# A change to a kernel

A Trainium2 kernel in Tile. Each change is traced through the code before it is run; then its result is given, and at the end why.

## The inputs

From the reference program:

~~~python
D_MODEL = 1024
BATCH = 1
SEQ = 2048
DEPTH = 1
CHUNK = 64
SSD_HEADS = 16
SSD_HEAD_DIM = 64
SSD_INNER = SSD_HEADS * SSD_HEAD_DIM
SSD_GROUPS = 2
SSD_STATE = 128
SSD_CONV = 4
SSD_SCAN_CHUNK = CHUNK
CONV_DIM = SSD_INNER + 2 * SSD_GROUPS * SSD_STATE
SB_HEADS = 16
SB_HEAD_DIM = 64
SB_INNER = SB_HEADS * SB_HEAD_DIM
SB_BLOCK = 128
N_BRANCH = 2
IN_SIZES = (SSD_INNER, CONV_DIM, SSD_HEADS, SB_INNER, SB_INNER, SB_INNER, SB_INNER, N_BRANCH * D_MODEL)
IN_COLS = sum(IN_SIZES)
EPS = 1e-6
kernel_name = "hybrid_ssd_stickbreaking_gated_block"
_drawn_inputs = setup_inputs
def setup_inputs(seed: int = 0) -> dict:
    key = jax.random.key(seed)
    ks = jax.random.split(key, 16)
    f32 = jnp.float32
    x = jax.random.normal(ks[0], (BATCH, SEQ, D_MODEL), f32)
    norm_pre = 1.0 + 0.05 * jax.random.normal(ks[1], (DEPTH, D_MODEL), f32)
    w_in = jax.random.normal(ks[2], (DEPTH, D_MODEL, IN_COLS), f32) * D_MODEL ** -0.5
    b_gate = 0.02 * jax.random.normal(ks[3], (DEPTH, N_BRANCH * D_MODEL), f32)
    conv_w = jax.random.normal(ks[4], (DEPTH, SSD_CONV, CONV_DIM), f32) * SSD_CONV ** -0.5
    conv_b = 0.02 * jax.random.normal(ks[5], (DEPTH, CONV_DIM), f32)
    u = jax.random.uniform(ks[6], (DEPTH, SSD_HEADS), f32)
    dt0 = jnp.exp(u * (math.log(0.1) - math.log(0.001)) + math.log(0.001))
    dt_bias = dt0 + jnp.log(-jnp.expm1(-dt0))
    a_log = jnp.log(jax.random.uniform(ks[7], (DEPTH, SSD_HEADS), f32, 1.0, 16.0))
    d_skip = 1.0 + 0.05 * jax.random.normal(ks[8], (DEPTH, SSD_HEADS), f32)
    ssd_norm = 1.0 + 0.05 * jax.random.normal(ks[9], (DEPTH, SSD_INNER), f32)
    w_ssd_proj = jax.random.normal(ks[10], (DEPTH, SSD_INNER, D_MODEL), f32) * SSD_INNER ** -0.5
    w_sb_proj = jax.random.normal(ks[11], (DEPTH, SB_INNER, D_MODEL), f32) * SB_INNER ** -0.5
    w_out = jax.random.normal(ks[12], (DEPTH, D_MODEL, D_MODEL), f32) * D_MODEL ** -0.5
    norm_post = 1.0 + 0.05 * jax.random.normal(ks[13], (DEPTH, D_MODEL), f32)
    return {"x": x, "norm_pre": norm_pre, "w_in": w_in, "b_gate": b_gate,
            "conv_w": conv_w, "conv_b": conv_b, "dt_bias": dt_bias, "a_log": a_log,
            "d_skip": d_skip, "ssd_norm": ssd_norm, "w_ssd_proj": w_ssd_proj,
            "w_sb_proj": w_sb_proj, "w_out": w_out, "norm_post": norm_post}
def setup_inputs(seed=0):
    import zlib
    import numpy as np
    out = dict(_drawn_inputs(seed))
    spreads = {}
    factors = {'b_gate': 8.0, 'conv_b': 2.862, 'd_skip': 3.058}
    for name, (base, spread) in spreads.items():
        noise = np.random.default_rng([zlib.crc32(name.encode()), seed]).standard_normal(out[name].shape)
        drawn = base * np.exp(spread * noise) if base else spread * noise
        out[name] = __import__('jax').numpy.asarray(drawn.astype(out[name].dtype))
    for name, factor in factors.items():
        out[name] = (out[name] * factor).astype(out[name].dtype)
    return out
~~~

## The kernel

This version passes the check below.

~~~python
import heapq
from contextlib import ExitStack
import concourse.bass as bass
import concourse.tile as tile
from concourse import mybir
from concourse._compat import with_exitstack
from concourse.masks import make_identity
F32 = mybir.dt.float32
F32R = mybir.dt.float32r
BF16 = mybir.dt.bfloat16
I32 = mybir.dt.int32
AF = mybir.ActivationFunctionType
ALU = mybir.AluOpType
PSUM = bass.MemoryType.PSUM
DRAM = bass.MemoryType.DRAM
P = 128
D = 1024
KT = D // P
TB = 512
HEADS = 16
HD = 64
EPS = 1e-6
WARM = 24
FW = (0.8, 0.9, 1.0, 1.0, 1.1, 1.2)
COL_Z = 0
COL_X = 1024
COL_B = 2048
COL_C = 2304
COL_DT = 2560
COL_Q = 2576
COL_K = 3600
COL_V = 4624
COL_ZSB = 5648
COL_G = 6672
ROW_NP = 0
ROW_BG = 8
ROW_CW = 24
ROW_CB = 72
ROW_SN = 84
NROW = 92
@with_exitstack
def hybrid_kernel(ctx, tc, x, norm_pre, w_in, b_gate, conv_w, conv_b, dt_bias, a_log, d_skip,
                  ssd_norm, w_ssd_proj, w_sb_proj, w_out, norm_post, out, dbg=None):
    nc = tc.nc
    L = x.shape[1]
    NTB = L // TB
    NCH = L // P
    CPB = TB // P
    x, w_in, out = x[0], w_in[0], out[0]
    w_ssd, w_sb, w_o = w_ssd_proj[0], w_sb_proj[0], w_out[0]
    last_pe = [None]
    def chain(i):
        if last_pe[0] is not None:
            tc.add_manual_dep(
                i.ins, last_pe[0].ins.name,
                mybir.DependencyInfo(mybir.DependencyClass.NoSync, mybir.DependencyReason.DATA),
                reason="order of the tensor engine")
        last_pe[0] = i
    def matmul(*a, **k):
        chain(nc.tensor.matmul(*a, **k))
    def transpose(*a):
        chain(nc.tensor.transpose(*a))
    def opened(*a, **k):
        cm = tc.tile_pool(*a, **k)
        return cm.__enter__(), lambda: cm.__exit__(None, None, None)
    cst = ctx.enter_context(tc.tile_pool(name="cst", bufs=1))
    drp = ctx.enter_context(tc.tile_pool(name="drp", bufs=1, space=DRAM))
    pp, close_pp = opened(name="pp", bufs=2, space=PSUM)
    ident = cst.tile([P, P], F32, name="ident")
    make_identity(nc, ident)
    tri = cst.tile([P, P], F32, name="tri")
    nc.gpsimd.memset(tri, 1.0)
    nc.gpsimd.affine_select(out=tri, in_=tri, compare_op=ALU.is_ge, fill=0.0, base=0,
                            pattern=[[1, P]], channel_multiplier=-1)
    ones = cst.tile([P, P], F32, name="ones")
    nc.vector.memset(ones, 1.0)
    pv = cst.tile([P, NROW], F32, name="pv")
    dsk = cst.tile([P, HEADS // 2], F32, name="dsk")
    def newton_rsqrt(v, y, t):
        nc.vector.tensor_single_scalar(t.bitcast(I32), v.bitcast(I32), 1, op=ALU.logical_shift_right)
        nc.vector.tensor_scalar(y.bitcast(I32), t.bitcast(I32), -1.0, 1597463007.0,
                                op0=ALU.mult, op1=ALU.add)
        for _ in range(3):
            nc.vector.tensor_mul(t, y, y)
            nc.vector.scalar_tensor_tensor(t, t, -0.5, v, op0=ALU.mult, op1=ALU.mult)
            nc.vector.scalar_tensor_tensor(y, t, 1.5, y, op0=ALU.add, op1=ALU.mult)
    kst = [drp.tile([P, L], F32, name=f"kst{h}") for h in range(HEADS)]
    qst = [drp.tile([P, L], F32, name=f"qst{h}") for h in range(HEADS)]
    vst = [drp.tile([L, 4, P], F32, name=f"vst{i}") for i in range(HEADS // 4)]
    csd = drp.tile([HEADS, L], F32, name="csd")
    ytd = [drp.tile([D, TB], F32, name=f"ytd{t}") for t in range(NTB)]
    otd = [drp.tile([D, TB], F32, name=f"otd{t}") for t in range(NTB)]
    zsd = [drp.tile([D, TB], F32, name=f"zsd{t}") for t in range(NTB)]
    gtd = [drp.tile([2 * D, TB], F32, name=f"gtd{t}") for t in range(NTB)]
    hp, close_hp = opened(name="hp", bufs=8)
    def big(dtype, name):
        return hp.tile([P, KT, TB], dtype, name=name, tag="h", bufs=8)
    hh, hl = [], []
    KH = KT // 2
    def prep_w(pool, bufs, src, col0, eng=None):
        hi, lo = [], []
        for half in range(2):
            raw = pool.tile([P, KH, P], F32, name="wraw", tag="wraw", bufs=2)
            nc.sync.dma_start(
                raw, src[half * KH * P:(half + 1) * KH * P, col0:col0 + P].rearrange("(k p) c -> p k c", p=P))
            h = pool.tile([P, KH, P], F32R, name="whi", tag="whi", bufs=bufs)
            nc.scalar.copy(h, raw)
            l = pool.tile([P, KH, P], F32R, name="wlo", tag="wlo", bufs=bufs)
            (eng or nc.vector).tensor_tensor(l, raw, h.bitcast(F32), op=ALU.subtract)
            hi.append(h)
            lo.append(l)
        return hi, lo
    def product(ps, w, sh, sl):
        hi, lo = w
        for k in range(KT):
            wh, wl = hi[k // KH][:, k % KH, :], lo[k // KH][:, k % KH, :]
            matmul(ps, wh, sh[:, k, :], start=(k == 0), stop=False)
            yield
            matmul(ps, wh, sl[:, k, :], start=False, stop=False)
            yield
            matmul(ps, wl, sh[:, k, :], start=False, stop=(k == KT - 1))
            yield
    def proj(w, tb, done):
        ps = pp.tile([P, TB], F32, name="proj", tag="pp")
        yield from product(ps, w, hh[tb], hl[tb])
        done(ps)
    clock = [0, 0]
    events = []
    def later(delay, fn):
        clock[1] += 1
        heapq.heappush(events, (clock[0] + delay, clock[1], fn))
    def run(gen):
        for _ in gen:
            clock[0] += 1
            while events and events[0][0] <= clock[0]:
                heapq.heappop(events)[2]()
    def flush():
        while events:
            heapq.heappop(events)[2]()
    def stage_qk(i, tb, hlt):
        c0 = COL_DT + i * P
        r = max(0, COL_Q - c0)
        while r < P:
            ch = c0 + r - COL_Q
            dst, ch = (qst, ch) if ch < D else (kst, ch - D)
            head, d0 = ch // HD, ch % HD
            n = min(HD - d0, P - r)
            dr = dst[head].rearrange("(s d) t -> d s t", s=2)
            nc.sync.dma_start(dr[d0:d0 + n, :, tb * TB:(tb + 1) * TB], hlt[r:r + n].bitcast(F32))
            r += n
    def done_qk(pool, i, tb, nb=2):
        def done(ps):
            hlt = pool.tile([P, 2, TB], F32R, name="hlt", tag="hlt", bufs=nb)
            nc.scalar.copy(hlt[:, 0, :], ps)
            nc.vector.tensor_sub(hlt[:, 1, :], ps, hlt[:, 0, :].bitcast(F32))
            stage_qk(i, tb, hlt)
        return done
    def done_z(j, tb):
        def done(ps):
            z = gz.tile([P, TB], F32, name="zb", tag="gz", bufs=2)
            nc.scalar.activation(z, ps, AF.Sigmoid)
            nc.vector.tensor_mul(z, z, ps)
            nc.sync.dma_start(zsd[tb][j * P:(j + 1) * P, :], z)
        return done
    def done_g(j, tb):
        def done(ps):
            z = gz.tile([P, TB], F32, name="zb", tag="gz", bufs=2)
            nc.scalar.activation(z, ps, AF.Sigmoid, bias=pv[:, ROW_BG + j:ROW_BG + j + 1])
            nc.sync.dma_start(gtd[tb][j * P:(j + 1) * P, :], z)
        return done
    wa, close_wa = opened(name="wa", bufs=2)
    WA = 4
    gz, close_gz = opened(name="gz", bufs=2)
    def prep_a(col0, eng=None):
        return prep_w(wa, WA, w_in, col0, eng)
    scn, close_scn = opened(name="sc", bufs=1)
    dtn = scn.tile([P, HEADS, NCH], F32, name="dtn")
    csn = scn.tile([P, HEADS, NCH], F32, name="csn")
    dec = scn.tile([P, HEADS, NCH], F32, name="dec")
    el = scn.tile([P, HEADS, NCH], F32, name="el")
    ev, close_ev = opened(name="ev", bufs=2)
    with tc.tile_pool(name="p0", bufs=2) as p0, tc.tile_pool(name="p0p", bufs=1, space=PSUM) as p0p:
        def load_x(tb):
            ts = []
            for c in range(CPB):
                xt = p0.tile([P, D], F32, name="xt", tag="xt", bufs=8)
                nc.sync.dma_start(xt, x[(tb * CPB + c) * P:(tb * CPB + c + 1) * P, :])
                ts.append(xt)
            return ts
        nc.scalar.square(pv[:, 0:1], ones[:, 0:1])
        xs0 = load_x(0)
        pvr = p0.tile([NROW, P], F32, name="pvr", bufs=1)
        nc.scalar.dma_start(pvr[ROW_NP:ROW_NP + 8], norm_pre.rearrange("o (r c) -> (o r) c", c=P))
        nc.scalar.dma_start(pvr[ROW_BG:ROW_BG + 16], b_gate.rearrange("o (r c) -> (o r) c", c=P))
        nc.scalar.dma_start(pvr[ROW_CW:ROW_CW + 48], conv_w.rearrange("o i (r c) -> (o i r) c", c=P))
        nc.scalar.dma_start(pvr[ROW_CB:ROW_CB + 12], conv_b.rearrange("o (r c) -> (o r) c", c=P))
        nc.scalar.dma_start(pvr[ROW_SN:ROW_SN + 8], ssd_norm.rearrange("o (r c) -> (o r) c", c=P))
        warm = p0p.tile([P, TB], F32, name="warm", tag="xtp", bufs=3)
        for _ in range(WARM):
            matmul(warm[:, :P], ones, ones, start=True, stop=True)
        def per_head(t):
            return t.unsqueeze(2).to_broadcast([P, HEADS, NCH])
        dps = p0p.tile([P, NCH, HEADS], F32, name="dps", tag="dps", bufs=1)
        def done_dt(tb):
            stage = done_qk(ev, 0, tb)
            def done(ps):
                dtr = p0.tile([HEADS, TB], F32, name="dtr", tag="dtr", bufs=2)
                nc.vector.tensor_copy(dtr, ps[:HEADS])
                stage(ps)
                def tr():
                    for c in range(CPB):
                        transpose(dps[:, tb * CPB + c, :], dtr[:, c * P:(c + 1) * P], ident[:HEADS, :HEADS])
                later(12, tr)
            return done
        def normalize(xs):
            for c0 in range(0, CPB, 2):
                ss, v, r, t = (p0.tile([P, 2], F32, name=n, tag=n, bufs=4) for n in ("ss", "v", "r", "t"))
                for c in range(2):
                    sq = p0.tile([P, D], F32, name="sq", tag="sq", bufs=1)
                    nc.scalar.activation(sq, xs[c0 + c], AF.Square, accum_out=ss[:, c:c + 1])
                with tc.high_priority():
                    nc.vector.tensor_scalar(v, ss, 1.0 / D, EPS, op0=ALU.mult, op1=ALU.add)
                    newton_rsqrt(v, r, t)
                for c in range(2):
                    nc.vector.tensor_scalar_mul(xs[c0 + c], xs[c0 + c], r[:, c:c + 1])
        def turn(tb, xs, k):
            ps = p0p.tile([P, TB], F32, name="xtp", tag="xtp", bufs=3)
            for c in range(CPB):
                transpose(ps[:, c * P:(c + 1) * P], xs[c][:, k * P:(k + 1) * P], ident)
            g = pv[:, ROW_NP + k:ROW_NP + k + 1]
            nc.scalar.mul(hh[tb][:, k, :], ps, g)
            nc.vector.scalar_tensor_tensor(hl[tb][:, k, :], ps, g, hh[tb][:, k, :].bitcast(F32),
                                           op0=ALU.mult, op1=ALU.subtract)
        hh += [big(F32R, f"hh{tb}") for tb in range(NTB)]
        hl += [big(F32R, f"hl{tb}") for tb in range(NTB)]
        normalize(xs0)
        w0 = prep_a(COL_DT, nc.gpsimd)
        pvp = pp.tile([P, TB], F32, name="pvp", tag="pp")
        transpose(pvp[:, :NROW], pvr, ident[:NROW, :NROW])
        nc.vector.tensor_copy(pv, pvp[:, :NROW])
        dsk_r = p0.tile([P, HEADS], F32, name="dsk_r", bufs=1)
        nc.sync.dma_start(dsk_r, d_skip.to_broadcast([P, HEADS]))
        dsk_v = dsk_r.rearrange("p (j two) -> p j two", two=2)
        nc.vector.tensor_copy(dsk[0:HD], dsk_v[0:HD, :, 0])
        nc.vector.tensor_copy(dsk[HD:P], dsk_v[HD:P, :, 1])
        bias = p0.tile([P, HEADS], F32, name="bias", bufs=1)
        nc.sync.dma_start(bias, dt_bias.to_broadcast([P, HEADS]))
        arow = p0.tile([P, HEADS], F32, name="arow", bufs=1)
        nc.sync.dma_start(arow, a_log.to_broadcast([P, HEADS]))
        nc.scalar.activation(arow, arow, AF.Exp)
        nc.vector.tensor_scalar_mul(arow, arow, -1.0)
        for k in range(KT):
            turn(0, xs0, k)
        w1 = prep_a(COL_DT + P)
        for tb in range(NTB):
            if tb + 1 < NTB:
                xs = load_x(tb + 1)
                normalize(xs)
                for k in range(KT):
                    later(6 + 5 * k, lambda tb=tb, xs=xs, k=k: turn(tb + 1, xs, k))
            run(proj(w0, tb, done_dt(tb)))
            run(proj(w1, tb, done_qk(ev, 1, tb)))
        w8 = prep_a(COL_DT + 8 * P)
        def softplus():
            shp = [P, HEADS, NCH]
            def tmp(name):
                return p0.tile(shp, F32, name=name, tag=name, bufs=1)
            xr, e, z, z2, pl, adt = (tmp(n) for n in ("xr", "e", "z", "z2", "pl", "adt"))
            nc.vector.tensor_tensor(xr, dps.rearrange("p c h -> p h c"), per_head(bias), op=ALU.add)
            nc.vector.scalar_tensor_tensor(e, xr, -1.0, xr, op0=ALU.mult, op1=ALU.max)
            nc.scalar.activation(e, e, AF.Exp, scale=-1.0)
            nc.vector.tensor_scalar_add(z, e, 2.0)
            nc.vector.reciprocal(z, z)
            nc.vector.tensor_mul(z, z, e)
            nc.vector.tensor_mul(z2, z, z)
            nc.vector.tensor_scalar_mul(pl, z2, 1.0 / 19.0)
            for n in range(17, 1, -2):
                nc.vector.scalar_tensor_tensor(pl, pl, 1.0 / n, z2, op0=ALU.add, op1=ALU.mult)
            nc.vector.scalar_tensor_tensor(pl, pl, 1.0, z, op0=ALU.add, op1=ALU.mult)
            nc.vector.tensor_scalar_max(xr, xr, 0.0)
            nc.vector.scalar_tensor_tensor(dtn, pl, 2.0, xr, op0=ALU.mult, op1=ALU.add)
            nc.vector.tensor_tensor(adt, dtn, per_head(arow), op=ALU.mult)
            return adt
        HC = HEADS * NCH
        csf = csn.rearrange("p h c -> p (h c)")
        def cumulate(adt):
            adf = adt.rearrange("p h c -> p (h c)")
            csp = p0p.tile([P, HC], F32, name="csp", tag="csp", bufs=1)
            matmul(csp, tri, adf, start=True, stop=True)
            ttp = p0p.tile([P, HC], F32, name="ttp", tag="ttp", bufs=1)
            matmul(ttp, ones, adf, start=True, stop=True)
            nc.scalar.copy(csf, csp)
            nc.scalar.activation(el.rearrange("p h c -> p (h c)"), ttp, AF.Exp)
            df = dec.rearrange("p h c -> p (h c)")
            nc.vector.tensor_sub(df, ttp, csf)
            nc.scalar.activation(df, df, AF.Exp)
        def cumulated():
            csv = csd.rearrange("h (c t) -> (h c) t", t=P)
            for r0 in range(0, HC, P):
                n = min(P, HC - r0)
                tp = p0p.tile([P, P], F32, name="cstp", tag="xtp", bufs=3)
                transpose(tp[:n], csf[:, r0:r0 + n], ident)
                ct = p0.tile([P, P], F32, name="cst_t", tag="ct", bufs=2)
                nc.vector.tensor_copy(ct[:n], tp[:n])
                nc.sync.dma_start(csv[r0:r0 + n], ct[:n])
        def chain_dt():
            adt = softplus()
            later(36, lambda: cumulate(adt))
            later(50, cumulated)
        later(14, chain_dt)
        for tb in range(NTB):
            run(proj(w8, tb, done_qk(ev, 8, tb)))
            if tb == 0:
                w9 = prep_a(COL_DT + 9 * P)
        flush()
    VW = 256
    vch = [(COL_V - 16, 16 + VW)] + [(COL_V + i * VW, VW) for i in range(1, 4)]
    with tc.tile_pool(name="va", bufs=2) as va, tc.tile_pool(name="vp", bufs=2, space=PSUM) as vp:
        kn = va.tile([P, NCH, 16], F32, name="kn", bufs=1)
        def prep_v(i):
            c0, cw = vch[i]
            vh, vl = [], []
            for k in range(KT):
                raw = va.tile([P, cw], F32, name="vraw", tag="vraw", bufs=4)
                nc.sync.dma_start(raw, w_in[k * P:(k + 1) * P, c0:c0 + cw])
                h = va.tile([P, cw], F32R, name="vhi", tag="vhi", bufs=12)
                nc.scalar.copy(h, raw)
                l = va.tile([P, cw], F32R, name="vlo", tag="vlo", bufs=12)
                nc.vector.tensor_sub(l, raw, h.bitcast(F32))
                vh.append(h)
                vl.append(l)
            return vh, vl
        def unit_v(i, c, wv):
            c0, cw = vch[i]
            vh, vl = wv
            off = cw - VW
            tb, o = c // CPB, (c % CPB) * P
            ps = vp.tile([P, TB], F32, name="vps", tag="vps", bufs=3)
            for k in range(KT):
                xh, xl = hh[tb][:, k, o:o + P], hl[tb][:, k, o:o + P]
                matmul(ps[:, :cw], xh, vh[k], start=(k == 0), stop=False)
                yield
                matmul(ps[:, :cw], xh, vl[k], start=False, stop=False)
                yield
                matmul(ps[:, :cw], xl, vh[k], start=False, stop=(k == KT - 1))
                yield
            if off:
                nc.vector.tensor_copy(kn[:, c, :], ps[:, :16])
            v = va.tile([P, 4, 2, HD], F32R, name="vt", tag="vt", bufs=3)
            src = ps[:, off:cw].rearrange("p (h d) -> p h d", d=HD)
            nc.scalar.copy(v[:, :, 0, :], src)
            nc.vector.tensor_sub(v[:, :, 1, :], src, v[:, :, 0, :].bitcast(F32))
            nc.sync.dma_start(vst[i][c * P:(c + 1) * P], v.bitcast(F32).rearrange("p h s d -> p h (s d)"))
        def last_k():
            knf = kn.rearrange("p c d -> p (c d)")
            kd = kst[HEADS - 1].rearrange("(s d) t -> d s t", s=2)
            for r0 in range(0, NCH * 16, P):
                n = min(P, NCH * 16 - r0)
                tp = vp.tile([P, P], F32, name="ktp", tag="ktp")
                transpose(tp[:n], knf[:, r0:r0 + n], ident)
                kt = va.tile([P, 2, P], F32R, name="kt", tag="kt")
                nc.scalar.copy(kt[:n, 0, :], tp[:n])
                nc.vector.tensor_sub(kt[:n, 1, :], tp[:n], kt[:n, 0, :].bitcast(F32))
                for c in range(n // 16):
                    t0 = (r0 // 16 + c) * P
                    nc.sync.dma_start(kd[HD - 16:HD, :, t0:t0 + P], kt[c * 16:(c + 1) * 16].bitcast(F32))
        wv = prep_v(0)
        for tb in range(NTB):
            run(proj(w9, tb, done_qk(ev, 9, tb)))
        for i in range(len(vch)):
            for c in range(NCH):
                if c == max(0, NCH - 6) and i + 1 < len(vch):
                    nxt = prep_v(i + 1)
                run(unit_v(i, c, wv))
            if i == 0:
                later(20, last_k)
            if i + 1 < len(vch):
                wv = nxt
        wb = prep_a(COL_B)
        flush()
    close_ev()
    sa, close_sa = opened(name="sa", bufs=1)
    sp, close_sp = opened(name="sp", bufs=1, space=PSUM)
    def chunked(t):
        return t.rearrange("p (c q) -> p c q", q=P)
    halo = {}
    def conv(ps, tb, ct, tag, bufs):
        xp = sa.tile([P, TB + 4], F32, name="xp", tag="xp", bufs=2)
        nc.scalar.copy(xp[:, 3:TB + 3], ps)
        if tb == 0:
            nc.vector.memset(xp[:, 0:3], 0.0)
        else:
            nc.vector.tensor_copy(xp[:, 0:3], halo[ct][:, TB:TB + 3])
        halo[ct] = xp
        acc = sa.tile([P, TB], F32, name="acc", tag="acc", bufs=1)
        nc.vector.tensor_scalar_mul(acc, xp[:, 0:TB], pv[:, ROW_CW + ct:ROW_CW + ct + 1])
        for i in range(1, 4):
            col = ROW_CW + 12 * i + ct
            nc.vector.scalar_tensor_tensor(acc, xp[:, i:i + TB], pv[:, col:col + 1], acc,
                                           op0=ALU.mult, op1=ALU.add)
        cb = pv[:, ROW_CB + ct:ROW_CB + ct + 1]
        o = sa.tile([P, TB], F32, name=tag, tag=tag, bufs=bufs)
        nc.scalar.activation(o, acc, AF.Sigmoid, bias=cb)
        nc.vector.scalar_tensor_tensor(o, acc, cb, o, op0=ALU.add, op1=ALU.mult)
        return o
    ZB = 3
    state = {}
    def tr4(dst, src):
        for c in range(CPB):
            transpose(dst[:, c * P:(c + 1) * P], src[:, c * P:(c + 1) * P], ident)
    def ssd(j, tb, xT, z, bn, sc, cT):
        hs = slice(2 * j, 2 * j + 2)
        cs = slice(tb * CPB, (tb + 1) * CPB)
        box = {}
        def tok(t):
            return t[:, hs, cs].rearrange("p h c -> p c h").unsqueeze(3).to_broadcast([P, CPB, 2, HD])
        def heads(t):
            return t.rearrange("p (c h d) -> p c h d", h=2, d=HD)
        def natural():
            ps = sp.tile([P, TB], F32, name="xnp", tag="tr", bufs=2)
            tr4(ps, xT)
            xd = box["xd"] = sa.tile([P, TB], F32, name="xd", tag="xd", bufs=2)
            nc.vector.tensor_tensor(heads(xd), heads(ps), tok(dtn), op=ALU.mult)
            xe = box["xe"] = sa.tile([P, TB], F32, name="xe", tag="xe", bufs=1)
            nc.gpsimd.tensor_tensor(heads(xe), heads(xd), tok(dec), op=ALU.mult)
        def decays():
            box["at"], box["ce"] = [], []
            for h in range(2):
                hd = 2 * j + h
                cb = sa.tile([P, TB], F32, name="csb", tag="csb", bufs=2)
                nc.sync.dma_start(cb, csd[hd:hd + 1, tb * TB:(tb + 1) * TB].to_broadcast([P, TB]))
                dl = sa.tile([P, TB], F32, name="dl", tag="dl", bufs=2)
                for c in range(CPB):
                    nc.vector.tensor_scalar(dl[:, c * P:(c + 1) * P], cb[:, c * P:(c + 1) * P],
                                            csn[:, hd, tb * CPB + c:tb * CPB + c + 1], 0.0,
                                            op0=ALU.subtract, op1=ALU.min)
                nc.scalar.activation(dl, dl, AF.Exp)
                nc.vector.tensor_mul(dl, dl, sc[tb])
                nc.scalar.activation(cb, cb, AF.Exp)
                nc.vector.tensor_mul(cb, cb, cT[tb])
                box["at"].append(dl)
                box["ce"].append(cb)
        def states():
            xe = box["xe"]
            stp = sp.tile([P, TB], F32, name="stp", tag="st", bufs=2)
            for c in range(CPB):
                matmul(stp[:, c * P:(c + 1) * P], bn[tb][:, c * P:(c + 1) * P],
                       xe[:, c * P:(c + 1) * P], start=True, stop=True)
            S = box["S"] = sa.tile([P, CPB + 1, P], F32, name="S", tag="S", bufs=2)
            if tb == 0:
                nc.vector.memset(S[:, 0, :], 0.0)
            else:
                nc.vector.tensor_copy(S[:, 0, :], state[j][:, CPB, :])
            for c in range(CPB):
                for h in range(2):
                    d = slice(h * HD, (h + 1) * HD)
                    nc.vector.scalar_tensor_tensor(
                        S[:, c + 1, d], S[:, c, d], el[:, 2 * j + h, tb * CPB + c:tb * CPB + c + 1],
                        stp[:, c * P + h * HD:c * P + (h + 1) * HD], op0=ALU.mult, op1=ALU.add)
            state[j] = S
        def output(c0, c1):
            if c0 == 0:
                box["yp"] = sp.tile([P, TB], F32, name="yp", tag="y", bufs=2)
            yp, xd, S = box["yp"], box["xd"], box["S"]
            for c in range(c0, c1):
                cols = slice(c * P, (c + 1) * P)
                for step in range(2):
                    for h in range(2):
                        dst = yp[h * HD:(h + 1) * HD, cols]
                        xc = slice(c * P + h * HD, c * P + (h + 1) * HD)
                        if step == 0:
                            matmul(dst, xd[:, xc], box["at"][h][:, cols], start=True, stop=False)
                        else:
                            matmul(dst, S[:, c, h * HD:(h + 1) * HD], box["ce"][h][:, cols],
                                   start=False, stop=True)
            if c1 == CPB:
                nc.vector.scalar_tensor_tensor(xT, xT, dsk[:, j:j + 1], yp, op0=ALU.mult, op1=ALU.add)
                nc.vector.tensor_mul(z, z, xT)
                nc.sync.dma_start(ytd[tb][j * P:(j + 1) * P, :], z)
        later(38, natural)
        later(24, decays)
        later(57, states)
        later(86, lambda: output(0, CPB))
    for g in range(2):
        bT, bn, sc, cT = [], [], [], []
        wc = prep_a(COL_C + g * P)
        def done_b(tb):
            def done(ps):
                b = conv(ps, tb, 8 + g, "bT", NTB)
                bT.append(b)
                def nat():
                    pt = sp.tile([P, TB], F32, name="bnp", tag="tr", bufs=2)
                    tr4(pt, b)
                    n = sa.tile([P, TB], F32, name="bn", tag="bn", bufs=NTB)
                    nc.scalar.copy(n, pt)
                    bn.append(n)
                later(40, nat)
            return done
        def done_c(tb):
            def done(ps):
                cc = conv(ps, tb, 10 + g, "cT", NTB)
                cT.append(cc)
                def scores():
                    pt = sp.tile([P, TB], F32, name="scp", tag="tr", bufs=2)
                    b = bT[tb]
                    for c in range(CPB):
                        cols = slice(c * P, (c + 1) * P)
                        matmul(pt[:, cols], b[:, cols], cc[:, cols], start=True, stop=True)
                    nc.vector.tensor_tensor(chunked(b), chunked(pt), tri.unsqueeze(1).to_broadcast([P, CPB, P]),
                                            op=ALU.mult)
                    sc.append(b)
                later(40, scores)
            return done
        for tb in range(NTB):
            run(proj(wb, tb, done_b(tb)))
        for tb in range(NTB):
            if tb == NTB - 1:
                wz = prep_a(COL_Z + 4 * g * P)
            run(proj(wc, tb, done_c(tb)))
        wx = prep_a(COL_X + 4 * g * P)
        for j in range(4 * g, 4 * g + 4):
            for tb in range(NTB):
                zt = []
                def done_zs(ps):
                    z = sa.tile([P, TB], F32, name="zs", tag="zs", bufs=ZB)
                    nc.scalar.activation(z, ps, AF.Sigmoid)
                    nc.vector.tensor_mul(z, z, ps)
                    zt.append(z)
                def done_x(ps):
                    xT = conv(ps, tb, j, "xT", 3)
                    ssd(j, tb, xT, zt[0], bn, sc, cT)
                run(proj(wz, tb, done_zs))
                if tb == NTB - 1:
                    if j % 4 < 3:
                        wz = prep_a(COL_Z + (j + 1) * P)
                    elif g == 0:
                        wb = prep_a(COL_B + P)
                    else:
                        wz = prep_a(COL_ZSB)
                run(proj(wx, tb, done_x))
                if tb == NTB - 1 and j % 4 < 3:
                    wx = prep_a(COL_X + (j + 1) * P)
    for tb in range(NTB):
        run(proj(wz, tb, done_z(0, tb)))
        if tb == 0:
            wg = prep_a(COL_G)
    flush()
    close_sp()
    close_sa()
    close_scn()
    ab, close_ab = opened(name="ab", bufs=1)
    ap, close_ap = opened(name="ap", bufs=1, space=PSUM)
    def tile_units(src, col0, done, last=False):
        w = prep_w(wa, WA, w_in, col0)
        for tb in range(NTB):
            yield from proj(w, tb, done(tb))
            if last and tb == 0:
                later(2, lambda: first_y(box_y))
    def fill_h():
        gate = 1
        for pr in range(HEADS // 2):
            if pr < 6:
                for i in (pr + 2, pr + 10):
                    yield from tile_units(w_in, COL_DT + i * P, lambda tb: done_qk(ab, i, tb, 1))
            if pr < 7:
                yield from tile_units(w_in, COL_ZSB + (pr + 1) * P,
                                      lambda tb: done_z(pr + 1, tb))
            ng = 2 if pr < 6 else (3 if pr == 6 else 16 - gate)
            for _ in range(ng):
                if gate < 16:
                    g = gate
                    gate += 1
                    yield from tile_units(w_in, COL_G + g * P, lambda tb: done_g(g, tb),
                                          last=(g == 15))
    rings = {}
    def ring(name, pieces):
        rings[name] = [pieces, 0]
    def piece(name):
        r = rings[name]
        r[1] += 1
        return r[0][r[1] % len(r[0])]
    def split(src, h, l, eng=None):
        nc.scalar.copy(h, src)
        (eng or nc.vector).tensor_tensor(l, src, h.bitcast(F32), op=ALU.subtract)
    def y_load(tb, g, rn, gap=0):
        raws = [piece(rn) for _ in range(4)]
        s0, s1, v, r = [piece(rn) for _ in range(4)]
        for k in range(4):
            nc.sync.dma_start(raws[k], ytd[tb][(4 * g + k) * P:(4 * g + k + 1) * P, :])
        def square(k, s0, s1):
            nc.scalar.square(s0, raws[k])
            if k:
                nc.gpsimd.tensor_tensor(s0, s0, s1, op=ALU.add)
        for k in range(4):
            if gap:
                later(gap * (k + 1), lambda k=k, s0=s0, s1=s1: square(k, s0, s1))
            else:
                square(k, s0, s1)
            s0, s1 = s1, s0
        return raws, s1, s0, v, r
    def y_norm(g, st, pool, tag, bufs):
        raws, acc, _, v, _ = st
        sps = pool.tile([P, TB], F32, name="sps", tag=tag, bufs=bufs)
        for c in range(CPB):
            matmul(sps[:, c:c + 1], acc[:, c * P:(c + 1) * P], ones[:, 0:1], start=True, stop=True)
        v, r, t = v[:, 0:CPB], v[:, CPB:2 * CPB], v[:, 2 * CPB:3 * CPB]
        nc.vector.tensor_scalar(v, sps[:, :CPB], 1.0 / 512, EPS, op0=ALU.mult, op1=ALU.add)
        with tc.high_priority():
            newton_rsqrt(v, r, t)
        def spread(gap=0, then=None):
            rb = pool.tile([P, TB], F32, name="rb", tag=tag, bufs=bufs)
            for c in range(CPB):
                matmul(rb[:, c * P:(c + 1) * P], r[:, c:c + 1].to_broadcast([P, P]), ident, start=True, stop=True)
            def scale(k):
                kt = 4 * g + k
                nc.vector.scalar_tensor_tensor(raws[k], raws[k], pv[:, ROW_SN + kt:ROW_SN + kt + 1], rb,
                                               op0=ALU.mult, op1=ALU.mult)
                if then is not None:
                    then(k)
            for k in range(4):
                if gap:
                    later(gap * (k + 1), lambda k=k: scale(k))
                else:
                    scale(k)
        return spread
    def y_split(g, st, yh, yl, eng=None):
        for k in range(4):
            split(st[0][k], yh[:, 4 * g + k, :], yl[:, 4 * g + k, :], eng)
    box_y = {}
    TBO = list(reversed(range(NTB)))
    def first_y(box):
        tb = TBO[0]
        scr = big(F32, "scr")
        mp = box["mp"] = big(F32, "mp")
        ring("a", [scr[:, i, :] for i in range(KT)])
        ring("o", [mp[:, i, :] for i in range(KT)])
        sts = [y_load(tb, 0, "a", 5), y_load(tb, 1, "o", 7)]
        def norms():
            yh, yl = big(F32R, "yh"), big(F32R, "yl")
            box["y"] = yh, yl
            def put(g, k):
                split(sts[g][0][k], yh[:, 4 * g + k, :], yl[:, 4 * g + k, :], nc.gpsimd)
            box["put"] = put
            box[0](4, lambda k: put(0, k))
        def norms1():
            box[1](4, lambda k: box["put"](1, k))
            later(17, lambda: ring("o", rings["a"][0]))
        def sums():
            for g in range(2):
                box[g] = y_norm(g, sts[g], pp, "pp", 2)
        later(36, sums)
        later(56, norms)
        later(70, norms1)
    def fill_y(box):
        tb, mp, y = TBO[0], box["mp"], box["y"]
        for dt in range(KT):
            w = prep_w(wa, WA, w_ssd, dt * P)
            ps = pp.tile([P, TB], F32, name="proj", tag="pp")
            yield from product(ps, w, *y)
            gt = piece("o")
            nc.sync.dma_start(gt, gtd[tb][dt * P:(dt + 1) * P, :])
            nc.vector.tensor_mul(mp[:, dt, :], gt, ps)
    n_main = 12 * 4 * 24 + 7 * 4 * 24 + 15 * 4 * 24
    n_main = n_main * NTB // 4
    steps = [(h, qs, kc) for h in range(HEADS) for qs in reversed(range(NTB)) for kc in reversed(range(qs + 1))]
    last_head = min(i for i, s in enumerate(steps) if s[0] == HEADS - 1)
    fills = {"gen": fill_h(), "left": n_main, "pos": 6 * last_head, "acc": 0.0, "late": False}
    def tick():
        clock[0] += 1
        while events and events[0][0] <= clock[0]:
            heapq.heappop(events)[2]()
    def fill(i):
        f = fills
        if f["pos"] <= 0:
            for _ in f["gen"]:
                tick()
            if f["late"]:
                return
            f.update(gen=fill_y(box_y), left=8 * 24, pos=6 * (len(steps) - last_head) - 3, acc=0.0, late=True)
        f["acc"] += f["left"] / f["pos"] * FW[i]
        f["pos"] -= 1
        while f["acc"] >= 1.0:
            f["acc"] -= 1.0
            f["left"] -= 1
            if next(f["gen"], 0) == 0:
                f["left"] = 0
                break
            tick()
    kts, vts, qts, pos, carry, ws = {}, {}, {}, {}, {}, {}
    def attn_load(s):
        if s >= len(steps):
            return
        h, qs, kc = steps[s]
        if (h, qs) not in qts:
            qa = ab.tile([P, TB], F32R, name="qa", tag="qa", bufs=2)
            qb = ab.tile([P, TB], F32R, name="qb", tag="qb", bufs=2)
            cols = slice(qs * TB, (qs + 1) * TB)
            nc.sync.dma_start(qa.bitcast(F32), qst[h][:, cols])
            nc.sync.dma_start(qb[0:HD].bitcast(F32), qst[h][HD:P, cols])
            nc.sync.dma_start(qb[HD:P].bitcast(F32), qst[h][0:HD, cols])
            qts[h, qs] = qa, qb
        if (h, kc) not in kts:
            k = ab.tile([P, TB], F32R, name="kt", tag="kt", bufs=4)
            nc.sync.dma_start(k.bitcast(F32), kst[h][:, kc * TB:(kc + 1) * TB])
            v = ab.tile([P, CPB, P], F32R, name="vt", tag="vt", bufs=4)
            nc.sync.dma_start(v.bitcast(F32), vst[h // 4][kc * TB:(kc + 1) * TB, h % 4, :].rearrange(
                "(c p) d -> p c d", p=P))
            kts[h, kc], vts[h, kc] = k, v
    def attn_qk(s, i):
        if s >= len(steps):
            return
        h, qs, kc = steps[s]
        diag = kc == qs
        W = (i + 1) * P if diag else TB
        qa, qb = qts[h, qs]
        k = kts[h, kc]
        qc = slice(i * P, (i + 1) * P)
        lg = ap.tile([P, TB], F32, name="lg", tag="lg", bufs=2)
        matmul(lg[:, :W], qa[:, qc], k[:, :W], start=True, stop=False)
        matmul(lg[:, :W], qb[:, qc], k[:, :W], start=False, stop=True)
        t = ab.tile([P, TB + 1], F32, name="tc", tag="tc", bufs=5)
        nc.gpsimd.memset(t[:, W:W + 1], 1.0)
        nc.scalar.activation(t[:, :W], lg[:, :W], AF.Sigmoid, scale=-0.125)
        w = ab.tile([P, TB], F32, name="sw", tag="sw", bufs=6)
        nc.scalar.activation(w[:, :W], lg[:, :W], AF.Sigmoid, scale=0.125)
        if diag:
            nc.gpsimd.affine_select(out=t[:, W - P:W], in_=t[:, W - P:W], compare_op=ALU.is_gt, fill=1.0, base=0,
                                    pattern=[[-1, P]], channel_multiplier=1)
            nc.gpsimd.affine_select(out=w[:, W - P:W], in_=w[:, W - P:W], compare_op=ALU.is_gt, fill=0.0, base=0,
                                    pattern=[[-1, P]], channel_multiplier=1)
        tr = t[:, W::-1]
        nc.vector.tensor_tensor_scan(tr, tr, tr, 1.0 if diag else carry[h, qs, i], ALU.mult, ALU.min)
        nc.vector.tensor_mul(w[:, :W], w[:, :W], t[:, 1:W + 1])
        if kc > 0:
            c = ab.tile([P, 1], F32, name="cy", tag="cy", bufs=8)
            nc.gpsimd.tensor_copy(c, t[:, 0:1])
            carry[h, qs, i] = c
        ws[s, i] = w
    wts = {}
    def attn_tr(s, kb):
        h, qs, kc = steps[s]
        q0 = kb if kc == qs else 0
        lo = q0 * P
        tp = ap.tile([P, TB], F32, name="wtp", tag="wtp", bufs=3)
        for i in range(q0, CPB):
            transpose(tp[:, i * P:(i + 1) * P], ws[s, i][:, kb * P:(kb + 1) * P], ident)
        wh = ab.tile([P, TB], F32R, name="wh", tag="wh", bufs=3)
        nc.scalar.copy(wh[:, lo:], tp[:, lo:])
        wl = ab.tile([P, TB], F32R, name="wl", tag="wl", bufs=3)
        nc.vector.tensor_sub(wl[:, lo:], tp[:, lo:], wh[:, lo:].bitcast(F32))
        wts[s, kb] = lo, wh, wl
    def attn_av(s, kb):
        h, qs, kc = steps[s]
        lo, wh, wl = wts.pop((s, kb))
        if (h, qs) not in pos:
            pos[h, qs] = ap.tile([P, TB], F32, name="po", tag="po", bufs=1)
        po, v = pos[h, qs], vts[h, kc]
        first = kc == qs and kb == 0
        final = kc == 0 and kb == CPB - 1
        matmul(po[:, lo:], v[:, kb, :], wh[:, lo:], start=first, stop=False, skip_group_check=True)
        matmul(po[:, lo:], v[:, kb, :], wl[:, lo:], start=False, stop=final, skip_group_check=True)
        if final:
            e0 = (h % 2) * HD
            mine, other = slice(e0, e0 + HD), slice(HD - e0, P - e0)
            z = ab.tile([P, TB], F32, name="zl", tag="zl", bufs=1)
            nc.sync.dma_start(z[mine], zsd[qs][h * HD:(h + 1) * HD, :])
            o = gz.tile([P, TB], F32, name="o", tag="gz", bufs=2)
            nc.scalar.copy(o[mine], po[other])
            nc.vector.tensor_add(o[mine], o[mine], po[mine])
            nc.vector.tensor_mul(o[mine], o[mine], z[mine])
            nc.sync.dma_start(otd[qs][h * HD:(h + 1) * HD, :], o[mine])
    attn_load(0)
    attn_load(1)
    for tb in range(NTB):
        if tb == NTB - 1:
            for i in range(CPB):
                later(1 + 6 * i, lambda i=i: attn_qk(0, i))
        run(proj(wg, tb, done_g(0, tb)))
    flush()
    for s in range(len(steps)):
        attn_load(s + 2)
        for i in range(CPB):
            attn_tr(s, i)
            attn_qk(s + 1, i)
            if i >= 2:
                attn_av(s, i - 2)
            fill(i)
        for i in range(2, CPB):
            attn_av(s, i)
            fill(i + 2)
    for _ in fills["gen"]:
        pass
    close_ap()
    close_ab()
    with tc.tile_pool(name="fc", bufs=1) as fc, tc.tile_pool(name="fp", bufs=1, space=PSUM) as fp:
        woh = [fc.tile([P, D], F32R, name=f"woh{k}") for k in range(KT)]
        wol = [fc.tile([P, D], F32R, name=f"wol{k}") for k in range(KT)]
        npb = []
        def load_wo(k):
            for n in range(2):
                ns = slice(n * TB, (n + 1) * TB)
                raw = piece("o")
                nc.sync.dma_start(raw, w_o[k * P:(k + 1) * P, ns])
                split(raw, woh[k][:, ns], wol[k][:, ns])
        def prep_o(tb):
            oh, ol = big(F32R, "oh"), big(F32R, "ol")
            for k in range(KT):
                o = piece("a")
                nc.sync.dma_start(o, otd[tb][k * P:(k + 1) * P, :])
                split(o, oh[:, k, :], ol[:, k, :])
            return oh, ol
        def combine(tb, dt, po, part, mh, ml):
            gt = piece("o")
            nc.sync.dma_start(gt, gtd[tb][D + dt * P:D + (dt + 1) * P, :])
            nc.vector.tensor_mul(gt, gt, po)
            nc.vector.tensor_add(gt, gt, part)
            split(gt, mh[:, dt, :], ml[:, dt, :])
        def out_unit(tb, c, n, mh, ml, pss, ss):
            ps = fp.tile([P, TB], F32, name="po", tag="po", bufs=5)
            ns = slice(n * TB, (n + 1) * TB)
            cs = slice(c * P, (c + 1) * P)
            for k in range(KT):
                matmul(ps, mh[:, k, cs], woh[k][:, ns], start=(k == 0), stop=False)
                yield
                matmul(ps, mh[:, k, cs], wol[k][:, ns], start=False, stop=False)
                yield
                matmul(ps, ml[:, k, cs], woh[k][:, ns], start=False, stop=(k == KT - 1))
                yield
            pss.append(ps)
            sq = piece("o")
            nc.scalar.activation(sq, ps, AF.Square, accum_out=ss[:, n:n + 1])
        def out_done(tb, c, pss, ss):
            r0 = (tb * CPB + c) * P
            v = fc.tile([P, 1], F32, name="v1", tag="v1", bufs=2)
            nc.vector.tensor_add(v, ss[:, 0:1], ss[:, 1:2])
            nc.vector.tensor_scalar(v, v, 1.0 / D, EPS, op0=ALU.mult, op1=ALU.add)
            r = fc.tile([P, 1], F32, name="r1", tag="r1", bufs=2)
            t = fc.tile([P, 1], F32, name="t1", tag="t1", bufs=2)
            newton_rsqrt(v, r, t)
            for n in range(2):
                ns = slice(n * TB, (n + 1) * TB)
                xt = piece("o")
                nc.sync.dma_start(xt, x[r0:r0 + P, ns])
                ot = piece("o")
                nc.vector.scalar_tensor_tensor(ot, pss[n], r, npb[n], op0=ALU.mult, op1=ALU.mult)
                (nc.vector if n else nc.gpsimd).tensor_tensor(ot, ot, xt, op=ALU.add)
                nc.sync.dma_start(out[r0:r0 + P, ns], ot)
        o_ops = prep_o(TBO[0])
        scr2 = big(F32, "scr2")
        npb = [scr2[:, n, :] for n in range(2)]
        for n in range(2):
            nc.sync.dma_start(npb[n], norm_post[:, n * TB:(n + 1) * TB].to_broadcast([P, TB]))
        ring("o", [scr2[:, i, :] for i in range(2, KT)])
        y_ops = None
        for it, tb in enumerate(TBO):
            nxt = TBO[it + 1] if it + 1 < NTB else None
            got = {}
            mh, ml = big(F32R, "mh"), big(F32R, "ml")
            for dt in range(KT):
                if it == 0:
                    part = box_y["mp"][:, dt, :]
                    load_wo(dt)
                else:
                    wy = prep_w(wa, WA, w_ssd, dt * P)
                    py = pp.tile([P, TB], F32, name="proj", tag="pp")
                    run(product(py, wy, *y_ops))
                    part = piece("o")
                    nc.sync.dma_start(part, gtd[tb][dt * P:(dt + 1) * P, :])
                    nc.vector.tensor_mul(part, part, py)
                wo = prep_w(wa, WA, w_sb, dt * P)
                po = pp.tile([P, TB], F32, name="proj", tag="pp")
                run(product(po, wo, *o_ops))
                combine(tb, dt, po, part, mh, ml)
                if dt == 3 and nxt is not None:
                    def load0():
                        got["g0"] = y_load(nxt, 0, "a")
                        def sum0():
                            later(28, y_norm(0, got["g0"], fp, "sq", 1))
                        later(44, sum0)
                    later(8, load0)
            if nxt is not None:
                def split0():
                    got["y"] = big(F32R, "yh"), big(F32R, "yl")
                    y_split(0, got["g0"], *got["y"])
                    got["g1"] = y_load(nxt, 1, "a")
                def norm1():
                    spread = y_norm(1, got["g1"], fp, "sq", 1)
                    def fin():
                        spread()
                        y_split(1, got["g1"], *got["y"])
                        got["o"] = prep_o(nxt)
                    later(28, fin)
                later(1, split0)
                later(60, norm1)
            for c in range(CPB):
                pss = []
                ss = fc.tile([P, 2], F32, name="ss", tag="ss", bufs=2)
                for n in range(2):
                    run(out_unit(tb, c, n, mh, ml, pss, ss))
                with tc.high_priority():
                    out_done(tb, c, pss, ss)
            if nxt is not None:
                flush()
                y_ops, o_ops = got["y"], got["o"]
    close_gz()
    close_wa()
    close_hp()
    close_pp()
    if dbg is not None:
        dbg(nc, dict(ytd=ytd, otd=otd, zsd=zsd, gtd=gtd, kst=kst, qst=qst, vst=vst, csd=csd))
_INS = ["x", "norm_pre", "w_in", "b_gate", "conv_w", "conv_b", "dt_bias", "a_log", "d_skip",
        "ssd_norm", "w_ssd_proj", "w_sb_proj", "w_out", "norm_post"]
def kernel(**inputs):
    import numpy as np
    import concourse.bacc as bacc
    from concourse.bass_utils import run_bass_kernel_spmd
    nc = bacc.Bacc("TRN2", target_bir_lowering=False, num_devices=1, dynamic_dma_scratch_size=1024)
    arrays, args = {}, []
    for name in _INS:
        a = np.ascontiguousarray(inputs[name])
        arrays[f"in_{name}"] = a
        args.append(nc.dram_tensor(f"in_{name}", a.shape, mybir.dt.from_np(a.dtype), kind="ExternalInput").ap())
    shape = inputs["x"].shape
    args.append(nc.dram_tensor("out", shape, F32, kind="ExternalOutput").ap())
    with tile.TileContext(nc) as tc:
        hybrid_kernel(tc, *args)
    r = run_bass_kernel_spmd(nc, [arrays], core_ids=[0])
    return r.results[0]["out"]
~~~

## The check

Each version is built for the chip and then run in the instruction-level simulator with its race detector on. The run must end, and the outputs must be finite and agree with the reference within bounds. A version can fail by a data race, a semaphore race, a deadlock, NaN or inf, wrong values, a read of memory that it has not written, or a refusal by the build. The simulator fills memory that was never written with NaN and refuses most reads of bytes that still belong to an earlier tile. Tile gives a tile its slot at its first write; tiles of one tag take their slots in the order in which the code first writes them, while other ready work may be reordered; a deadlock over slots is found when the kernel is built. The race detector takes semaphore waits and drains, with what follows from them, as order. Queue order serves between TensorE's matmuls and transposes, except in the row-tile case below; on another engine it does not order a compute instruction's write after an earlier compute instruction's read, whatever the distance. It also counts as data races, when nothing orders them, two engines on one PSUM bank and 32-partition quadrant, reads included; two matmuls from different row tiles of one tiling mode into one bank and quadrant; and two Pool instructions in which different Q7 cores both read or both write the same 16 partitions, the cores being counted from each operand's start partition. A wait on an engine's compute instruction covers its earlier compute instructions. Most reads of SBUF or PSUM bytes last written under another tensor's name are refused, padding included.

## Change 1, to the kernel above

~~~diff
--- before.py
+++ after.py
@@ -257,7 +257,7 @@
                 xs = load_x(tb + 1)
                 normalize(xs)
                 for k in range(KT):
-                    later(6 + 5 * k, lambda tb=tb, xs=xs, k=k: turn(tb + 1, xs, k))
+                    later((18 if tb == 0 else 8) + 4 * k, lambda tb=tb, xs=xs, k=k: turn(tb + 1, xs, k))
             run(proj(w0, tb, done_dt(tb)))
             run(proj(w1, tb, done_qk(ev, 1, tb)))
         w8 = prep_a(COL_DT + 8 * P)
@@ -479,7 +479,7 @@
                 nc.sync.dma_start(ytd[tb][j * P:(j + 1) * P, :], z)
         later(38, natural)
         later(24, decays)
-        later(57, states)
+        later(60, states)
         later(86, lambda: output(0, CPB))
     for g in range(2):
         bT, bn, sc, cT = [], [], [], []
@@ -648,9 +648,9 @@
         def sums():
             for g in range(2):
                 box[g] = y_norm(g, sts[g], pp, "pp", 2)
-        later(36, sums)
-        later(56, norms)
-        later(70, norms1)
+        later(42, sums)
+        later(62, norms)
+        later(76, norms1)
     def fill_y(box):
         tb, mp, y = TBO[0], box["mp"], box["y"]
         for dt in range(KT):
~~~

### Trace

1. The diff, hunk by hunk.
   - Hunk 1 moves the queued `turn(tb + 1, xs, k)` calls from `6 + 5 * k` to `18 + 4 * k` for tb 0 and `8 + 4 * k` after. It touches `xt`, PSUM tag `xtp`, and `hh`/`hl[tb+1]`.
   - Hunk 2 moves `states` from 57 to 60. It touches `xe`, `bn`, `stp` and `S`.
   - Hunk 3 moves `sums`, `norms`, `norms1` from 36/56/70 to 42/62/76. It touches the `scr` and `mp` pieces, tag `pp`, tiles `yh`/`yl` and ring `"o"`.
   - No shape, tag or buffer count changes.

2. Clock rule. `run` and `tick` add 1 to `clock[0]` after each yielded matmul, then fire events due at that count. If a unit starts at clock c, matmul m (from 0) is issued at c+m, after the events due at c+m and before those due at c+m+1.

3. Hunk 1: is `hh[tb+1]` complete before `proj(w0, tb+1)`? Each tb runs two projs, 48 ticks. For tb=0 the turns fire at 18, 22, ... 46. For tb=1 and tb=2 they fire at 8 ... 36. All precede 48. With tb=3, no turn is queued.
   The `xt` tag has 8 slots. `load_x(2)` reuses `xs0`, whose turns came before the loop; `load_x(3)` reuses the tiles of `load_x(1)`, read by 46 of tb 0. `tr` fires at 24+12=36 into `dps`, a separate bank, between the turns at 34 and 38. Each `xtp` tile is read by `nc.scalar.mul` and the vector subtract of its own turn, so three slots suffice. Closed by 46 < 48.

4. Hunk 2: let T be the call of `ssd`; the next is T+48. Events are decays 24, natural 38, states 60, output 86.
   `states` needs `box["xe"]` (38, earlier), and `output` needs `box["S"]` (86, later). The next natural, T+86, overwrites the single `xe` after states. `S` has two slots: the next states at T+108 takes the slot of S(n-1), last read by the output at T+38 and the states at T+60. Between 57 and 60 lies no other event.

5. Group boundary: after j=3, tb=3 the new `bn` tiles appear from T+24+40=T+64, and tb=3's at T+136. The old `bn[3]` is read at T+60. The lists are bound as arguments of `ssd`, so the rebinding in group 1 does not matter. The final output at T+86 lies inside the 96 ticks of `proj(wz, tb, done_z(0, tb))`. Hunk 2 closes.

6. Hunk 3: where does the clock start? `gate` goes from 1 by two over six pairs to 13, then three more at pr 6, so g=15 is the last unit of `fill_h`. After its tb=0 proj, at clock C, `later(2, ...)` queues `first_y`. Three more projs take 72 ticks, so `fill_h` ends at C+72. Attention matmuls do not tick, and the switch in `fill` drains the generator with ticks first. `fill_y` therefore starts at C+72 exactly.

7. New times: `first_y` C+2. Squares fire at gaps 5 and 7, the last at C+30. `sums` is C+44, `norms` C+64, `norms1` C+78. Is `box["y"]` set when `fill_y` reads it? C+64 < C+72, yes.
   Ring `"o"` is replaced at C+78+17=C+95, before `gt = piece("o")` at C+96. Closed, by one tick.

8. Are all slices of `yh` written before `product(ps, w, *y)` reads them? `box[0](4, ...)` puts k 0-3 at C+68, 72, 76, 80. The loop `for k in range(KT)` issues three matmuls per k, so `sh[:, k, :]` is first read at C+72+3k: C+72, 75, 78, 81. All four are in time.

9. For group 1, `box[1](4, ...)` puts at C+78+4(k+1): C+82, 86, 90, 94. First reads for k=4..7 are C+84, 87, 90, 93. k=4 and k=5 are in time. For k=6 the event due at 90 fires in the tick before the matmul at 90, so it is in time. For k=7 the matmul `matmul(ps, wh, sh[:, k, :], ...)` is issued at C+93, while `put(1, 3)`, the only writer of `yh[:, 7, :]`, is issued at C+94.

10. With the old delays the last put was C+72+16=C+88, ahead of C+93, so the count agrees with the passing code. The new read precedes its writer in program order, so Tile records no read-after-write edge; it can only hold the later write behind this matmul. The `yh` tile has its slot from earlier puts, in the tag `"h"` space formerly used by `hh`/`hl`. Slice 7 under the name `yh` has no writer yet, and its bytes belong to an earlier tile. `yl[:, 7, :]` is read at C+94, after the put, and is safe.

11. Ranking: hunks 1 and 2 close. Hunk 3 issues, on every schedule, one matmul that reads slice 7 of `yh` before its write. Operands remain legal and no cycle arises, so the forecast is a refused read in the simulator, before any comparison of values.

Verdict before the run: it reads memory that it has not written, or goes out of bounds (chance of passing: 4 in 100).

### Result

The version read memory that it had not written, or went out of bounds.

~~~text
RuntimeError: Attempt to read data for sbuf tensor yh_28137 (id: 4331) accessed memory that's potentially conflicting with
  - hl1_199 (line 97, id: 25)
~~~

## Trying a fix

Step 9 found this fault: slice 7 of `yh` is read at C+93 and written at C+94. The message's `yh_28137` (id 4331) is that tile, and `hl1_199` (id 25) the earlier owner of its bytes. A gap of 3 in `norms1` keeps the new start times.

~~~diff
--- before.py
+++ after.py
@@ -644,5 +644,5 @@
             box[0](4, lambda k: put(0, k))
         def norms1():
-            box[1](4, lambda k: box["put"](1, k))
+            box[1](3, lambda k: box["put"](1, k))
             later(17, lambda: ring("o", rings["a"][0]))
         def sums():
~~~

The puts of group 1 now fall at C+81, 84, 87 and 90, before the first reads at C+84, 87, 90 and 93; the put at 84 fires before the matmul at 84. The scale steps follow `rb`, made at C+78, and the last scale of group 0 at C+80. No space is added. The remaining risk is the two-slot tag `pp`, where the second `rb` waits for the first one's last scale, but that scale needs no later matmul. Chance of passing: 91 in 100.

The patched version passed the check.

The pass confirms the count: with a gap of 3 the last put falls at C+90, three ticks before the read of slice 7, though the patched version was not run on a chip. It is a cure, because the write is now issued before the read. It gives up one tick between the scale steps of group 1 and keeps every new delay. `later(75, norms1)` would by the same count also do.

## Why change 1 failed

Tile makes a read wait only for writes that precede it in program order, and the check refuses most reads of bytes that still belong to an earlier tile, this matmul's among them. The check states the second rule. Before the change `later(70, norms1)` kept the last put five ticks ahead of the read.

A chip would be harmed: by the code's order, the first output tile's product would take stale data of the earlier tile for slice 7 (not run).

The trace in hindsight. Steps 8 and 9 decided it, and they hold: they set each first read, C+72+3k, against the puts, and left k=7 as the only late slice. Step 10 rightly found that the matching read of `yl` follows the put.

The result settles that bytes read under the name `yh` were still charged to an earlier tile, `hl1`, as step 10 inferred from the tag `"h"`. The message names no slice; that it is slice 7 rests on the count in steps 8 and 9, which the patch bears out. The stop at this read gave no verdict on what follows it. The patched version keeps all three hunks and differs from the failing one only in one gap, so its pass supports steps 3 to 5 on the `turn` and `states` delays and step 7 on the ring switch, though no run tested a hunk alone. No second fault showed.

To carry over. When a change shifts delays that issue the writes of a tile, list the issue tick of every slice's writer against the tick of its first reader; checking that the tile handle exists, or that the first slices are ready, is not enough.
